# A change to a kernel

A Trainium2 kernel in raw Bass. Each change is traced through the code before it is run; then its result is given, and at the end why.

## The inputs

From the reference program:

~~~python
D_MODEL = 1024
BATCH = 1
SEQ = 512
DEPTH = 1
RWKV_HEADS = 8
RWKV_HEAD = 64
RWKV_W = RWKV_HEADS * RWKV_HEAD
DIFF_HEADS = 4
DIFF_QK = 64
DIFF_V = 2 * DIFF_QK
DIFF_W = DIFF_HEADS * DIFF_V
MIX_W = RWKV_W + DIFF_W
DECAY_LORA = 64
ICLR_LORA = 64
GATE_LORA = 160
RWKV_COLS = [RWKV_W, RWKV_W, RWKV_W, DECAY_LORA, ICLR_LORA, GATE_LORA]
SHIFT_COLS = sum(RWKV_COLS)
DIFF_COLS = [DIFF_HEADS * 2 * DIFF_QK, DIFF_HEADS * 2 * DIFF_QK, DIFF_W]
PROJ_W = SHIFT_COLS + sum(DIFF_COLS)
D_FF = 2816
FFN_RES = 0.5
Q_BLOCK = 128
NORM_EPS = 1e-6
GN_EPS = 64e-5
SUBLN_EPS = 1e-5
_first_inputs = first_inputs
_narrow_inputs = first_inputs
DEPTH_2 = 2
N_A_LAYERS = DEPTH_2 // 2
N_B_LAYERS = DEPTH_2 - N_A_LAYERS
EXPAND = 2
D_A = EXPAND * D_MODEL
POOL_WINDOWS = (2, 4, 8, 16)
N_POOL_GROUPS = len(POOL_WINDOWS)
POOL_GW = D_A // N_POOL_GROUPS
ATTN_PAIRS = ((128, 1), (512, 4), (2048, 16))
N_GROUPS = len(ATTN_PAIRS)
N_HEADS = 16
HEAD_DIM = D_MODEL // N_HEADS
BLK = 128
def setup_inputs(seed=0):
    out = dict(first_inputs(seed))
    for name, value in second_inputs(seed + 1).items():
        if name != "x":
            out[name + "_2"] = value
    for name, value in third_inputs(seed + 2).items():
        if name != "x":
            out[name + "_3"] = value
    return out
def setup_inputs(seed=0):
    import zlib
    import numpy as np
    out = dict(_drawn_inputs(seed))
    spreads = {}
    factors = {'mlstm_conv_b_3': 8.0}
    for name, (base, spread) in spreads.items():
        noise = np.random.default_rng([zlib.crc32(name.encode()), seed]).standard_normal(out[name].shape)
        drawn = base * np.exp(spread * noise) if base else spread * noise
        out[name] = __import__('jax').numpy.asarray(drawn.astype(out[name].dtype))
    for name, factor in factors.items():
        out[name] = (out[name] * factor).astype(out[name].dtype)
    return out
~~~

## The kernel

This version passes the check below. Parts that the changes do not touch are left out, as marked.

~~~python
import math
import concourse.bass as bass
from concourse import mybir
from concourse.alu_op_type import AluOpType as ALU
import numpy as np
from contextlib import ExitStack
F32 = mybir.dt.float32
F32R = mybir.dt.float32r
ACT = mybir.ActivationFunctionType
AX = mybir.AxisListType.X
P = 128
T = 512
D = 1024
KT = D // P
TT = T // P
# ... lines 16 to 155 left out
def together(attend, project):
    project = iter(project)
    for n in attend:
        for _ in range(n):
            next(project, None)
    for _ in project:
        pass
def pipeline(n, attend, project, following=()):
# ... lines 164 to 171 left out
    def __init__(self, nc, name, counts, step=1):
        self.sem, self.name, self.step, self.n = nc.alloc_semaphore(name), name, step, 0
        self.counts, self.at = counts.get(name, {}), {}
    def mark(self, *event, also=None):
        self.n += self.step
        for key in (event, also):
            if key:
                assert key not in self.at, (self.name, key)
                self.at[key] = self.n
        return self.sem, self.step
# ... lines 182 to 184 left out
    def latest(self):
        return self.sem, self.n
# ... lines 187 to 194 left out
class Kernel:
# ... lines 196 to 200 left out
        self.col_at, self.ncols, _ = column_plan()
        self.resident = sum(w for name, (_, w) in const_at.items() if name not in PASSING)
        self.bank = [nc.alloc_psum_tensor(f"bank{b}", [P, T], F32) for b in range(8)]
# ... lines 204 to 210 left out
        new = lambda name, shape, dt: kept.enter_context(self.nc.sbuf_tensor(f"{name}_{self.n_buffers}", [P, *shape], dt))
        return {name: tuple(new(f"{name}_{part}", shape, F32R) for part in ("hi", "lo")) if name in split
                else new(name, shape, F32) for name, shape in shapes.items()}
    def c(self, name, a=0, b=None):
        n0, w = self.const_at[name]
        return self.const[:, n0 + a:n0 + (w if b is None else b)]
# ... lines 217 to 258 left out
    def mm(self, out, w, rhs, start=True, stop=True):
        return self.pe.matmul(out, w, rhs, start=start, stop=stop, skip_group_check=True)
    def project(self, out, whi, wlo, rhi, rlo, first=True, last=True):
# ... lines 262 to 270 left out
    def transposes(self, bank, src, n=4):
# ... lines 272 to 274 left out
    def product(self, bank, lhs, rhs, first=True, last=True):
# ... lines 276 to 284 left out
    def plan_memory(self, kept):
        nc, new = self.nc, self.buffers
# ... lines 287 to 315 left out
        with ExitStack() as st:
# ... lines 317 to 319 left out
            with ExitStack() as st1:
                new(st1, keys=[4, T])
                rw.update(new(st1, ("lora_parts",), lora_parts=[3, T]))
            rw.update(new(st, AR=[2, 4, T], v=[4, T], gate=[4, T], masks=[6 * LC], reset=[T], rstd=[T], rt=[8],
                               less=[19], plast=[4, NCH], st=[16], lam=[8]))
            with ExitStack() as st1:
                self.mh = new(st1, ("h",), h=[KT, T])
                self.mh["pre"] = {"sq": rw["v"][:, 0:2, :], "acc": rw["v"][:, 2, :], "rstd": rw["rstd"]}
                rw.update(new(st1, raw=[2, T + 1]))
                with ExitStack() as st2:
                    self.da = new(st2, vT=[T], V=[2, TT, P], e=[2, T], pd=[T], pt=[TT, P], o=[T], sq=[T], rstd=[T])
                    self.da.update({"q": rw["gate"][:, 0:2, :], "k": rw["gate"][:, 2:4, :], "st": rw["st"], "lam": rw["lam"]})
                with ExitStack() as st2:
                    rw.update(new(st2, ED=[4, NCH, LC + 1], EG=[4, T]))
            rw["dif"], rw["tmp"] = self.mix[:, 0:2, :], self.mix[:, 2:4, :]
            rw["lora"] = rw["AR"][:, 0, 0:3, :]
            with ExitStack() as st1:
                rw.update(new(st1, bonus=[4, T]))
                with ExitStack() as st2:
                    tile = 4 * LC
                    b = new(st2, X=[tile], AK=[2, tile], RB=[2, tile], RK=[2, tile], BT=[2, tile], KT=[2, tile], VT=[2, tile], W=[2, tile],
                            pw_t=[tile], Ww=[tile], near=[tile], near_t=[tile], far=[tile], pw=[tile])
                    self.ch = {name: by_head(buf[:]) if len(buf.shape) == 2 else tuple(by_head(buf[:, n, :]) for n in (0, 1)) for name, buf in b.items()}
                with ExitStack() as st2:
                    self.mo = new(st2, ("parts",), parts=[4, T])
            for n, name in enumerate(("Wy", "Z", "U")):
                self.ch[name] = by_head(self.mix[:, n, 0:4 * LC])
            tiles = lambda buf: buf.rearrange("p a c t -> p (a c) t")
            self.mo["y"], post = tiles(rw["AR"]), tiles(rw["BK"])
            self.mo["post"] = {"rstd": post[:, 0, :], "sq": post[:, 1:3, :], "acc": post[:, 3, :]}
        with ExitStack() as st:
            self.po = new(st, ("act",), act=[16, T])
            with ExitStack() as st1:
                self.po.update(new(st1, ("pooled", "xs"), xs=[KT, T], u=[2, 16 + T], wa=[16 + T], wb=[16 + T], mean=[2, T], pooled=[4, T],
# ... lines 354 to 396 left out
    def pe_rms(self, tag, b):
        pe, s = self.pe, self.s
        for n in range(KT):
            pe.wait_ge(*s["squared"](tag, n))
            self.mm(self.bank[7][:], self.c("ones"), b["sq"][:, n % 2, :], n == 0, n == KT - 1).then_inc(*s["summed"].mark(tag, n))
    def act_rms(self, tag, src, b, eps, ready):
        act, s, sq, rstd = self.act, self.s, b["sq"], b["rstd"]
        for n in range(KT):
            act.wait_ge(*ready(n))
            if n >= 2:
                act.wait_ge(*s["summed"](tag, n - 2))
            act.activation(sq[:, n % 2, :], src[:, n, :], ACT.Square).then_inc(*s["squared"].mark(tag, n))
        self.act_log_and_exp()
        act.wait_ge(*s["summed"](tag, KT - 1))
        self.act_root(rstd[:], self.bank[7][:], 1.0 / D, eps, tag)
    def act_log_and_exp(self):
        self.act.preload_act_table_set("natural_log_exp_and_others")
    def act_root(self, out, mean_square, scale, eps, *tag):
        act, s = self.act, self.s
        act.activation(out, mean_square, ACT.Ln, bias=self.eps(eps), scale=scale).then_inc(*s["logged"].mark())
        act.wait_ge(*s["logged"].latest())
        act.activation(out, out, ACT.Exp, scale=-0.5).then_inc(*s["rooted"].mark(*tag))
# ... lines 419 to 460 left out
        dve.tensor_tensor(y[:, n, :], y[:, n, :], b["rstd"][:], ALU.mult).then_inc(*s["normed"].mark(tag, n))
# ... lines 462 to 468 left out
    def dve_h(self, tag, b, gain, h):
        dve, s, sq, rstd = self.dve, self.s, b["sq"], b["rstd"]
# ... lines 471 to 484 left out
            pool.tensor_tensor(h[1][:, n, :], b["sq"][:, 1, :], h[0][:, n, :].bitcast(F32),
                               ALU.subtract).then_inc(*s["pool_lo"].mark(tag, n))
# ... lines 487 to 491 left out
        bank = lambda part, u: self.bank[2 * (u % 3) + part][:]
# ... lines 493 to 543 left out
        for _ in range(n):
# ... lines 545 to 576 left out
        dve, s, sg, up, rstd, parts = self.dve, self.s, b["sg"], b["up"], b["pre"]["rstd"], b["act"]
# ... lines 578 to 588 left out
                dve.tensor_tensor(sg[:, u % 2, :], self.bank[2 * (u % 3)][:], rstd[:], ALU.mult).then_inc(*s["scaled"].mark(tag, 0, u))
# ... lines 590 to 594 left out
                dve.tensor_tensor(up[:], self.bank[2 * (u % 3) + 1][:], rstd[:], ALU.mult).then_inc(*s["scaled"].mark(tag, 1, u))
# ... lines 596 to 614 left out
    def act_parts(self, tag, src, parts, ready, n=KT):
# ... lines 616 to 655 left out
    def pe_qkv(self, tag, u, h, vT, coming=None, root=None, turn=None, banks=(2, 1)):
        pe, s = self.pe, self.s
        n, hi, lo = self.pe_slot()
        for part, bank in (("q", 0), ("k", banks[0]), ("v", 0)):
# ... lines 660 to 666 left out
            for k in range(0, KT, 2):
                if k:
                    yield
                if coming and u == 0 and part == "q":
                    for c in (k, k + 1):
                        pe.wait_ge(*s["dve_lo"](coming, c))
# ... lines 673 to 685 left out
        if u > 0:
            pe.wait_ge(*s["copied"](tag, "v", u - 1))
        elif banks[1] == banks[0]:
            pe.wait_ge(*s["copied"](tag, "k", 0))
# ... lines 690 to 704 left out
    def dve_qkv(self, tag, u, k, V, order=lambda ap: ap, split=lambda ap: ap, width=P, rstd=None, turn=None, banks=(2, 1)):
        dve, s, keys, values = self.dve, self.s, self.bank[banks[0]], self.bank[banks[1]]
        for part in ("q", "k", "v"):
            for n in range(3):
                yield
            if part == "k":
                dve.wait_ge(*s["projected"](tag, part, u))
                if rstd:
                    dve.tensor_tensor(k, keys[:], rstd[0][:], ALU.mult).then_inc(*s["copied"].mark(tag, "k", u))
                else:
                    dve.tensor_copy(split(k), order(keys[:])).then_inc(*s["copied"].mark(tag, "k", u))
# ... lines 716 to 719 left out
        if rstd and width == P:
            dve.tensor_tensor(V, values.rearrange("p (k c) -> p k c", c=P), rstd[1].unsqueeze(2).broadcast_to([P, TT, P]),
                              ALU.mult).then_inc(*s["copied"].mark(tag, "v", u))
        elif rstd:
            dve.tensor_tensor(V.rearrange("p k (a c) -> p k a c", a=2)[:, :, :, 0:HD], values.rearrange("p (k a c) -> p k a c", c=HD, a=2),
                              rstd[1].unsqueeze(2).unsqueeze(3).broadcast_to([P, TT, 2, HD]), ALU.mult).then_inc(*s["copied"].mark(tag, "v", u))
        elif width == P:
            dve.tensor_copy(V, values.rearrange("p (k c) -> p k c", c=P)).then_inc(*s["copied"].mark(tag, "v", u))
        else:
            dve.tensor_copy(V.rearrange("p k (a c) -> p k a c", a=2)[:, :, :, 0:HD],
                            values.rearrange("p (k a c) -> p k a c", c=HD, a=2)).then_inc(*s["copied"].mark(tag, "v", u))
    def diff_heads(self, attend, project, following, first=None):
# ... lines 732 to 736 left out
    def pe_mix_root(self):
        pre, lam, s = self.mh["pre"], self.da["lam"], self.s
# ... lines 739 to 741 left out
        self.mm(self.bank[4][:, 0:2], self.c("ones"), lam[:, 0:2]).then_inc(*s["summed"].mark("lam"))
    def pe_mix_turn(self):
        self.pe.wait_ge(*self.s["rooted"]("mixpre"))
        self.transposes(self.bank[3], self.rw["rstd"]).then_inc(*self.s["turned"].mark("rstd"))
# ... lines 746 to 752 stand in the diff
            pe.wait_ge(*s["act_step"]("lam"))
        def scores(i):
            W = (i + 1) * P
            if i:
                pe.wait_ge(*s["exped"]("d", head, i - 1))
            for c in (0, 1):
# ... lines 759 to 768 stand in the diff
            pe.wait_ge(*s["pt_moved"]("d", head, i))
# ... lines 770 to 778 stand in the diff
        first = project(0, 0)
        for n in range(KT):
            act.wait_ge(*s["x_done"]("f1", n))
            self.act_part("mixpre", self.mh["h"], n, "mix_pre_g")
            if n == 0:
                next(first)
            self.act_square("mixpre", pre, n, self.x[:, n, :], "pool_gathered")
        act.dma_start(self.rw["masks"][:], self.passing("rwkv")).then_inc(*s["rwkv_in"].mark())
        act.dma_start(self.rw["reset"][:], self.passing("reset")).then_inc(*s["reset_in"].mark())
        self.act_gathered_root("mixpre", pre, 1.0 / D, 1e-6)
        act.wait_ge(*s["summed"]("lam"))
# ... lines 790 to 792 left out
    def act_diff_part(self, head):
        self.act.wait_ge(*self.s["normed"]("d", head))
        self.act.activation(self.dparts[0][:, head, :], self.da["o"][:], ACT.Copy, scale=1.0 - LAM0).then_inc(*self.s["act_hi"].mark("d", head))
    def act_diff_attend(self, head, par):
        act, s, b = self.act, self.s, self.da
        sb, st = [self.bank[4], self.bank[5]], b["st"]
        def exps(i):
            W = (i + 1) * P
            scale = self.rw["rt"][:, i:i + 1]
            act.wait_ge(*s["masked"]("d", head, i))
# ... lines 803 to 828 stand in the diff
        added = self.dve_added("f1", self.f1["y"], self.f1["post"])
# ... lines 830 to 838 left out
        dve.memset(rw["raw"][:, :, 0:1], 0.0).then_inc(*step.mark())
        dve.memset(rw["lora"], 0.0).then_inc(*step.mark())
# ... lines 841 to 850 left out
        dve, s, rt, step = self.dve, self.s, self.rw["rt"], self.s["dve_step"]
# ... lines 852 to 855 left out
    def dve_diff_rest(self, head):
        dve, s = self.dve, self.s
        dve.wait_ge(*s["act_hi"]("d", head))
        dve.scalar_tensor_tensor(self.dparts[1][:, head, :], self.da["o"][:], 1.0 - LAM0, self.dparts[0][:, head, :].bitcast(F32), ALU.mult,
                                 ALU.subtract).then_inc(*s["dve_lo"].mark("d", head))
    def dve_diff_attend(self, head, par):
        dve, s, b = self.dve, self.s, self.da
        sb, st, lam, pd = [self.bank[4], self.bank[5]], b["st"], b["lam"], b["pd"]
        step = s["dve_step"]
        def weights(i):
            W = (i + 1) * P
            for c in (0, 1):
                dve.wait_ge(*s["scored"]("d", head, i, c))
                dve.tensor_tensor(sb[c][:, i * P:W], sb[c][:, i * P:W], self.c("causal"), ALU.add).then_inc(*step.mark())
                dve.wait_ge(*step.latest())
                dve.reduce_max(st[:, c:c + 1], sb[c][:, 0:W], AX).then_inc(*step.mark())
            dve.wait_ge(*step.latest())
            dve.tensor_scalar(st[:, 2:4], st[:, 0:2], self.rw["rt"][:, TT + i:TT + i + 1], None, ALU.mult).then_inc(*s["masked"].mark("d", head, i))
            dve.wait_ge(*s["exped"]("d", head, i))
            dve.reciprocal(st[:, 6:8], st[:, 4:6]).then_inc(*step.mark())
            dve.wait_ge(*step.latest())
            dve.tensor_tensor(st[:, 8:9], st[:, 7:8], lam[:, 5:6], ALU.mult).then_inc(*step.mark())
            dve.wait_ge(*step.latest())
            dve.tensor_scalar(pd[:, 0:W], b["e"][:, 0, 0:W], st[:, 6:7], None, ALU.mult).then_inc(*step.mark())
# ... lines 880 to 895 stand in the diff
    def pool_diff(self):
# ... lines 897 to 907 left out
    def pe_shifted(self, units):
        pe, s, h = self.pe, self.s, self.mh["h"]
        for u in units:
            n, half = SHIFTED.index(u), 0 if u == 14 else u % 2
            if half == 0:
                self.pair_slot = self.pe_slot()
            m, hi, lo = self.pair_slot
            pe.wait_ge(*(s["scaled"]("r", SHIFTED[n - 2]) if n >= 2 else s["copied"]("d", "k", 3) if n else s["moved"]("d", "v", 3)))
            for k in range(0, KT, 2):
                if k:
                    yield
                ins = self.project_slot(self.bank[2 * (n % 2)][:], hi, lo, KT * half + k, 2, h, k, k == 0, k == KT - 2)
            ins.then_inc(*s["projected"].mark("r", u, also=("slot", m) if half or u == 14 else None))
            yield
    def shifted_rows(self, u):
        return slice(0, 32 if u == 14 else P)
    def act_shifted(self, units):
        act, s, b = self.act, self.s, self.rw
        for u in units:
            j, rows = SHIFTED.index(u) % 2, self.shifted_rows(u)
            if u == 14 or u % 2 == 0:
                self.act_slot()
            for k in range(3):
                yield
            act.wait_ge(*s["scaled"]("r", u))
            act.activation(b["dif"][rows, j, :], b["raw"][rows, j, 0:T], ACT.Copy, scale=self.col("shift_mu", u)[rows]).then_inc(*s["moved"].mark("r", u))
            yield
    def dve_shifted(self, units):
        dve, s, b = self.dve, self.s, self.rw
        for u in units:
            n, rows = SHIFTED.index(u), self.shifted_rows(u)
            for k in range(3):
                yield
            dve.wait_ge(*s["projected"]("r", u))
            if n >= 2:
                dve.wait_ge(*s["copied"]("r", SHIFTED[n - 2]))
            dve.tensor_tensor(b["raw"][rows, n % 2, 1:T + 1], self.bank[2 * (n % 2)][rows, :], b["rstd"][rows, :], ALU.mult).then_inc(
                *s["scaled"].mark("r", u))
            if n and self.last_shifted != SHIFTED[n - 1]:
                self.dve_shift(SHIFTED[n - 1])
            yield
    def dve_shift(self, u):
        dve, s, b = self.dve, self.s, self.rw
        self.last_shifted = u
        j, rows = SHIFTED.index(u) % 2, self.shifted_rows(u)
        dst = b["lora"][:, u - 12, :] if u >= 12 else b["v"][:, u - 8, :] if u >= 8 else b["BK"][:, 1, u - 4, :] if u >= 4 else b["AR"][:, 1, u, :]
        dve.wait_ge(*s["moved"]("r", u))
        dve.scalar_tensor_tensor(dst[rows], b["raw"][rows, j, 1:T + 1], b["less"][rows, u:u + 1], b["dif"][rows, j, :], ALU.mult,
                                 ALU.add).then_inc(*s["copied"].mark("r", u))
# ... lines 957 to 969 stand in the diff
        for c in range(4):
            if c == 0:
                pe.wait_ge(*s["copied"]("d", "v", 3))
            elif c >= 2:
                pe.wait_ge(*s["moved"]("lw", c - 2))
            rows = slice(0, 64)
# ... lines 976 to 982 stand in the diff
            self.project(self.bank[4 + c][:], [hi[rows, c, :]], [lo[rows, c, :]], [up[0][rows, 0, :]], [up[1][rows, 0, :]]).then_inc(
                *s["projected"].mark("iclr", c))
        for c in range(4):
            pe.wait_ge(*(s["moved"]("gate", c - 2) if c >= 2 else s["moved"]("lw", c + 2)))
            self.project(self.bank[1 + 2 * (c % 2)][:], [hi[:, 4 + c, :], hi[0:32, 8 + c, :]], [lo[:, 4 + c, :], lo[0:32, 8 + c, :]],
                         [up[0][:, 1, :], up[0][0:32, 2, :]], [up[1][:, 1, :], up[1][0:32, 2, :]]).then_inc(
# ... lines 989 to 999 stand in the diff
        run = lambda *units: together((), self.act_shifted(units))
        def square(c):
            act.wait_ge(*s["copied"]("r", 4 + c))
            if c >= 2:
                act.wait_ge(*s["summed"]("kk", c - 2))
            act.activation(tmp[:, c % 2, :], k[:, c, :], ACT.Square, scale=self.col("rwkv_k_k", c)).then_inc(*s["squared"].mark("kk", c))
# ... lines 1006 to 1009 left out
        act.wait_ge(*s["copied"]("r", 14))
        act.activation(lora[0:64, 0, :], lora[0:64, 0, :], ACT.Tanh).then_inc(*s["act_step"].mark())
        act.activation(lora[:, 1:3, :], lora[:, 1:3, :], ACT.Sigmoid).then_inc(*s["act_step"].mark("lora"))
        act.wait_ge(*s["act_step"].latest())
        for n in range(3):
            act.copy(parts[0][:, n, :], lora[:, n, :]).then_inc(*s["act_hi"].mark("lora", n))
# ... lines 1016 to 1030 left out
        for c in range(4):
            act.wait_ge(*s["projected"]("gate", c))
            act.copy(b["gate"][:, c, :], self.bank[1 + 2 * (c % 2)][:]).then_inc(*s["moved"].mark("gate", c))
        self.act_log_and_exp()
        for c in range(4):
            act.activation(kk[:, c, :], kk[:, c, :], ACT.Ln).then_inc(*s["logged"].mark())
        act.wait_ge(*s["logged"].latest())
        act.activation(kk, kk, ACT.Exp, scale=-0.5).then_inc(*s["rooted"].mark("kk"))
        for c in range(4):
            if c < 2:
                act.wait_ge(*s["summed"]("kk", c + 2))
            else:
                act.wait_ge(*s["dve_step"]("k", c - 2))
            act.activation(tmp[:, c % 2, :], iclr[:, c, :], ACT.Identity, bias=b["less"][:, 15 + c:16 + c], scale=self.col("rwkv_k_a", c)).then_inc(
                *s["act_step"].mark("rate", c))
            if c == 1:
                run(0)
        for c in range(4):
            act.wait_ge(*s["dve_step"]("cum", c))
            act.activation(b["ED"][:, c, :, 1:LC + 1], b["EG"][:, c, :].rearrange("p (n l) -> p n l", l=LC), ACT.Exp, scale=LOG_DECAY).then_inc(
                *s["act_step"].mark("decay", c))
            act.wait_ge(*s["act_step"].latest())
# ... lines 1053 to 1059 stand in the diff
        r, kk, k, iclr, tmp, lora, parts = b["AR"][:, 1], b["AR"][:, 0], b["BK"][:, 1], b["BK"][:, 0], b["tmp"], b["lora"], b["lora_parts"]
        by_chunk = lambda ap: ap.rearrange("p (n l) -> p n l", l=LC)
        run = lambda *units: together((), self.dve_shifted(units))
        def rate(c):
            if c == 0:
                dve.wait_ge(*s["rooted"]("kk"))
            dve.scalar_tensor_tensor(kk[:, c, :], k[:, c, :], self.col("rwkv_k_k", c), kk[:, c, :], ALU.mult, ALU.mult).then_inc(*step.mark("kk", c))
            dve.wait_ge(*s["act_step"]("rate", c))
            dve.tensor_tensor(k[:, c, :], k[:, c, :], tmp[:, c % 2, :], ALU.mult).then_inc(*step.mark("k", c))
            dve.wait_ge(*step("kk", c))
            dve.tensor_tensor(iclr[:, c, :], kk[:, c, :], iclr[:, c, :], ALU.mult).then_inc(*step.mark("kk iclr", c))
        def scaled(c):
            if c >= 2:
                dve.wait_ge(*s["summed"]("rk", c - 2))
            dve.wait_ge(*s["copied"]("r", c))
            dve.scalar_tensor_tensor(tmp[:, c % 2, :], r[:, c, :], self.col("rwkv_r_k", c), k[:, c, :], ALU.mult, ALU.mult).then_inc(*step.mark("rk", c))
            dve.wait_ge(*s["act_step"]("growth", c))
            dve.wait_ge(*step.latest())
            for buf in (k, iclr):
                dve.tensor_tensor(buf[:, c, :], buf[:, c, :], b["EG"][:, c, :], ALU.mult).then_inc(*step.mark())
# ... lines 1080 to 1085 stand in the diff
            self.dve_rest("lora", lora, parts, n)
        run(6, 7)
        self.dve_shift(7)
        dve.memset(b["ED"][:, :, :, 0:1], 1.0).then_inc(*step.mark("ED"))
        dve.wait_ge(*s["dve_lo"].latest())
        for c in range(4):
            dve.wait_ge(*s["summed"]("kk", c))
            dve.tensor_scalar(kk[:, c, :], self.bank[4 + c][:], 1e-24, None, ALU.max).then_inc(*step.mark("floor", c))
# ... lines 1094 to 1100 left out
        run(1)
        rate(2)
        rate(3)
        run(2)
        scaled(0)
        run(3)
        scaled(1)
        run(8)
        scaled(2)
# ... lines 1110 to 1139 stand in the diff
        return tuple(self.rw[name][:, :, :, now].rearrange("p a c l -> p c a l") for name in ("AR", "BK"))
    def chunk_mask(self, n):
        return self.rw["masks"][:, n * LC:(n + 1) * LC].unsqueeze(1).broadcast_to([P, 4, LC])
    def pe_prepare(self, ci, par):
        pe, s, b, B = self.pe, self.s, self.ch, self.bank
        (ar, bk), ident, v = self.chunk_inputs(ci), self.chunk_mask(5), self.rw["v"][:, :, ci * LC:(ci + 1) * LC]
# ... lines 1146 to 1187 left out
        for n, out in enumerate((b["Wy"], b["Wy"], b["W"][par])):
            yield
            pe.wait_ge(*(s["chunk_dve"](("W", n - 1), ci) if n else s["moved"]("far", ci)))
            self.product(B[4], b["near"], y).then_inc(*done(("W", n)))
# ... lines 1192 to 1197 stand in the diff
        act, s, b, B = self.act, self.s, self.ch, self.bank
        moved = s["moved"]
        def copy(name, dst, src):
            act.wait_ge(*s["product"]("c", name, ci))
            act.copy(dst, by_head(src[:, 0:4 * LC])).then_inc(*moved.mark(name, ci))
        yield
        copy("2t", b["pw_t"], B[6])
        yield
        copy("4t", b["near_t"], B[6])
        yield
        copy("8t", b["pw_t"], B[6])
        yield
        copy("BT", b["BT"][par], B[5])
        yield
        copy("Wt", b["pw"], B[4])
        copy("KT", b["KT"][par], B[5])
        yield
        copy("far", b["near"], B[6])
        yield
        yield
        copy("VT", b["VT"][par], B[5])
        yield
        yield
    def dve_prepare(self, ci, par):
        dve, s, b, B = self.dve, self.s, self.ch, self.bank
        step = s["chunk_dve"]
        near_mask, near_t_mask, far_mask, strict_mask, upto, ident = (self.chunk_mask(n) for n in range(6))
        near, near_t, far, pw, Ww = (b[n] for n in ("near", "near_t", "far", "pw", "Ww"))
        def copy(name, dst, src):
            dve.wait_ge(*s["product"]("c", name, ci))
            dve.tensor_copy(dst, by_head(src[:, 0:4 * LC])).then_inc(*step.mark(name, ci))
        def masked(name, dst, src, mask):
            dve.tensor_tensor(dst, src, mask, ALU.mult).then_inc(*step.mark(name, ci))
        def grow(name):
            dve.wait_ge(*s["product"]("c", name, ci))
            dve.tensor_tensor(Ww, by_head(B[7][:, 0:4 * LC]), Ww, ALU.add).then_inc(*step.mark(name, ci))
        dve.wait_ge(*s["product"]("c", "BA", ci))
        masked("near", near, by_input(B[7])[:, :, 0, :], near_mask)
        dve.wait_ge(*s["product"]("c", "AB", ci))
        masked("near_t", near_t, by_head(B[6][:, 0:4 * LC]), near_t_mask)
        dve.wait_ge(*step("near", ci))
        dve.tensor_tensor(Ww, near, ident, ALU.add).then_inc(*step.mark("W0", ci))
        yield
        copy("2", pw, B[4])
        masked("far", far, by_input(B[7])[:, :, 0, :], far_mask)
        masked("RB", b["RB"][par], by_input(B[7])[:, :, 1, :], upto)
        yield
        copy("4", near, B[4])
        grow("grow2")
        dve.wait_ge(*s["product"]("c", "KA", ci))
        masked("AK", b["AK"][par], by_input(B[5])[:, :, 0, :], strict_mask)
        masked("RK", b["RK"][par], by_input(B[5])[:, :, 1, :], upto)
        yield
        grow("grow4")
        yield
        grow("grow8")
        yield
        yield
        for n, out in enumerate((b["Wy"], b["Wy"], b["W"][par])):
            yield
            dve.wait_ge(*s["product"]("c", ("W", n), ci))
            dve.tensor_tensor(out, by_head(B[4][:, 0:4 * LC]), Ww, ALU.add).then_inc(*step.mark(("W", n), ci))
        yield
    def pe_step(self, ci, par):
        pe, s, b, B = self.pe, self.s, self.ch, self.bank
        X, Z, U, ar = b["X"], b["Z"], b["U"], self.chunk_inputs(ci)[0]
# ... lines 1264 to 1268 left out
        if ci:
            pe.wait_ge(*s["chunk_dve"]("X", ci - 1))
# ... lines 1271 to 1297 left out
        step = s["chunk_dve"]
# ... lines 1299 to 1307 left out
        dve.tensor_tensor(b["X"], by_head(B[2][:, 0:4 * LC]), self.rw["plast"][:, :, ci:ci + 1].broadcast_to([P, 4, LC]), ALU.mult).then_inc(
            *step.mark("X", ci))
        yield 1
    def pe_rwkv_norm(self):
        pe, s, b = self.pe, self.s, self.norm_parts()
        slot = self.pe_slot()
        def head_sums(tag, c, src, ready, freed):
            pe.wait_ge(*ready)
            if freed:
                pe.wait_ge(*freed)
            self.mm(self.bank[6 + c % 2][:], self.c("headones"), src[:, c, :]).then_inc(*s["summed"].mark(tag, c))
# ... lines 1319 to 1339 left out
    def norm_parts(self):
        AR, BK = self.rw["AR"], self.rw["BK"]
# ... lines 1342 to 1362 left out
        dve, s, b, step = self.dve, self.s, self.norm_parts(), self.s["dve_step"]
# ... lines 1364 to 1375 left out
            dve.tensor_tensor(self.mix[:, c, :], dev[:, c, :], self.rw["gate"][:, c, :], ALU.mult).then_inc(*step.mark("mix", c))
# ... lines 1377 to 1535 left out
        dve, s, b, step, pad = self.dve, self.s, self.po, self.s["dve_step"], 16
# ... lines 1537 to 1603 left out
    def dve_layer_norm(self, tag, l, b, parts, gain=None, beside=()):
        dve, s, y, rstd = self.dve, self.s, b["y"], b["post"]["rstd"]
# ... lines 1606 to 1611 left out
        dve.wait_ge(*s["summed"](tag, "mean"))
        dve.tensor_scalar(rstd[:], self.bank[6][:], 1.0 / D, None, ALU.mult).then_inc(*s["dve_step"].mark())
# ... lines 1614 to 1635 left out
    def pe_dilated(self):
        b = self.dl
        project = lambda u: self.pe_qkv("g", u, b["xs"], b["vT"], "pox")
# ... lines 1639 to 1641 left out
    def pe_gates(self):
        pe, s, b = self.pe, self.s, self.dl
        for u in range(KT):
# ... lines 1645 to 1647 left out
            pe.wait_ge(*(s["moved"]("dg", u - 2) if u >= 2 else s["copied"]("g", "k", 23) if u else s["moved"]("g", "v", 23)))
# ... lines 1649 to 1654 left out
    def pe_dilated_attend(self, g, pair, par):
# ... lines 1656 to 1661 left out
        pe.wait_ge(*s["copied"]("g", "v", u))
        for first in range(0, TT, nt):
            for e in (0, 1):
# ... lines 1665 to 1669 left out
                for n in range(nt):
                    i = first + n
                    if g == 0 and i == 0:
                        self.mm(bank[:, 0:P], q[hp, 0:P], key[hp, 0:P])
                        ins = self.mm(bank[:, P:2 * P], q[hp, 0:P], key[hp, 0:P])
                    else:
                        keys = slice((i - 1) * P, (i + 1) * P) if g == 0 else slice(i * P, (i + 1) * P)
                        ins = self.mm(bank[:, n * kw:(n + 1) * kw], q[hp, i * P:(i + 1) * P], key[hp, keys])
# ... lines 1678 to 1684 stand in the diff
                yield 1 if g == 0 else 2
            for e in (0, 1):
                pe.wait_ge(*s["pt_moved"]("g", u, first, e))
                for n in range(nt):
# ... lines 1689 to 1691 left out
                    for z, (blk, kt) in enumerate(blocks):
                        ins = self.mm(out, b["PT"][:, e, blk * P:(blk + 1) * P], V[:, kt, e, :], z == 0, z == len(blocks) - 1)
# ... lines 1694 to 1700 left out
    def act_dilated(self):
        act, s, b = self.act, self.s, self.dl
        def project(u):
# ... lines 1704 to 1736 left out
    def act_gated_parts(self, c):
# ... lines 1738 to 1741 left out
        act.copy(b["parts"][0][:, c, :], b["gate"][:, c, :]).then_inc(*s["act_hi"].mark("do", c))
    def act_dilated_attend(self, g, pair, par):
# ... lines 1744 to 1746 left out
        for first in range(0, TT, nt):
            for e in (0, 1):
                act.wait_ge(*s["masked"]("g", u, first, e))
                act.activation(b["E"][:, e, :], b["S"][:, e, :], ACT.Exp).then_inc(*s["exped"].mark("g", u, first, e))
            if g == 2 and pair:
# ... lines 1752 to 1758 stand in the diff
                yield 1 if g == 0 else 2
        yield 1
# ... lines 1761 to 1765 left out
    def dve_dilated(self):
        dve, s, b = self.dve, self.s, self.dl
        def project(u):
# ... lines 1769 to 1775 left out
    def dve_gates(self):
        dve, s, b = self.dve, self.s, self.dl
        def multiply(u):
            dve.wait_ge(*s["moved"]("merged", u))
            dve.wait_ge(*s["moved"]("dg", u))
            dve.tensor_tensor(b["gate"][:, u, :], b["gate"][:, u, :], b["sg"][:, u % 2, :], ALU.mult).then_inc(*s["multiplied"].mark("dg", u))
# ... lines 1782 to 1792 left out
    def dve_dilated_attend(self, g, pair, par):
        dve, s, b, u, step = self.dve, self.s, self.dl, 8 * g + pair, self.s["dve_step"]
# ... lines 1795 to 1797 left out
        for first in range(0, TT, nt):
            for e in (0, 1):
                S, top = b["S"][:, e, :].rearrange("p (n k) -> p n k", k=kw), b["st"][:, e, 0:nt]
                if g == 0 and first == 0:
                    n1, _ = self.const_at["dist0a"]
# ... lines 1803 to 1811 left out
                dve.wait_ge(*step.latest())
                dve.tensor_tensor(S, S, top.unsqueeze(2).broadcast_to([P, nt, kw]), ALU.subtract).then_inc(*s["masked"].mark("g", u, first, e))
# ... lines 1814 to 1820 stand in the diff
                yield 1 if g == 0 else 2
            for e in (0, 1):
# ... lines 1823 to 1833 left out
        dve, s, b, step = self.dve, self.s, self.dl, self.s["dve_step"]
# ... lines 1835 to 1848 left out
        dve, s, b, step = self.dve, self.s, self.dl, self.s["dve_step"]
# ... lines 1850 to 1876 left out
    def act_merge(self, pair):
        act, s = self.act, self.s
        act.wait_ge(*s["turned"]("merged", pair))
        act.copy(permuted(self.dl["gate"][:, pair, :]), self.bank[3].rearrange("p (r a m) -> p r a m", r=4, a=4)).then_inc(
# ... lines 1881 to 2009 left out
        dve, s, b, l3, step = self.dve, self.s, self.se, self.l3, self.s["dve_step"]
# ... lines 2011 to 2053 left out
        dve, s, b, step, sel, iw = self.dve, self.s, self.se, self.s["dve_step"], self.l3["sel"], self.l3["iw"]
# ... lines 2055 to 2071 left out
        dve, step, sel, top = self.dve, self.s["dve_step"], self.l3["sel"], self.l3["top"][:]
# ... lines 2073 to 2081 left out
        dve, step, sel = self.dve, self.s["dve_step"], self.l3["sel"]
# ... lines 2083 to 2114 left out
        dve, s, b, step = self.dve, self.s, self.l3, self.s["dve_step"]
# ... lines 2116 to 2157 left out
    def act_mlstm_values(self):
        act, s, b, tmp = self.act, self.s, self.l3, self.ml["mub"][0][0:4]
# ... lines 2160 to 2180 left out
    def dve_mlstm_values(self, rounds):
        dve, s, b, c, step, r = self.dve, self.s, self.l3, self.ml, self.s["dve_step"], slice(0, 4)
        tmp, lf, total, one, z = c["mub"][0][r], c["hm"][r], c["thr"][0][r], c["rstd"][r], c["E"][r, 0, :]
        cs, nmu, arg, rstd = (b[name][r] for name in ("cs", "nmu", "arg", "rstd"))
# ... lines 2185 to 2272 left out
    def act_mlstm_heads(self):
# ... lines 2274 to 2280 left out
        def exps(hd, j):
            W, E, bias = T - j * P, c["E"][:, j % 2, :], b["ct"][:, j, hd:hd + 1]
            if j == 0:
                act.wait_ge(*s["dve_step"]("md", hd))
            if j >= 2:
                act.wait_ge(*s["mixed"]("m", hd, j - 2))
            elif hd:
                act.wait_ge(*s["mixed"]("m", hd - 1, j + 2))
            ins = act.activation(E[:, 0:P], c["md"][:, j, :], ACT.Exp, bias=bias)
            if W > P:
                ins = act.activation(E[:, P:W], c["mub"][hd % 2][:, (j + 1) * P:T], ACT.Exp, bias=bias)
            ins.then_inc(*s["exped"].mark("m", hd, j))
# ... lines 2293 to 2316 left out
    def dve_mlstm_heads(self, rounds):
        dve, s, b, c, step, hm = self.dve, self.s, self.l3, self.ml, self.s["dve_step"], self.ml["hm"]
# ... lines 2319 to 2327 left out
        def multiply(hd, j):
            W, E = T - j * P, c["E"][:, j % 2, 0:T - j * P]
# ... lines 2330 to 2431 left out
        dve.tensor_tensor(self.out_part(1, k), self.mix3[:, k, :], self.out_part(0, k).bitcast(F32), ALU.subtract).then_inc(*s["dve_lo"].mark("o3", k))
# ... lines 2433 to 2505 left out
    def act_dsa_attend(self, pair, par):
        act, s, b = self.act, self.s, self.ds
        def exps(i):
            W = (i + 1) * P
            for e in (0, 1):
                act.wait_ge(*s["masked"]("a", pair, i, e))
                act.activation(b["E"][:, e, 0:W], b["S"][:, e, 0:W], ACT.Exp, bias=b["st"][:, e, 1:2]).then_inc(*s["exped"].mark("a", pair, i, e))
# ... lines 2513 to 2530 left out
    def dve_dsa_attend(self, pair, par):
        dve, s, b, step, out = self.dve, self.s, self.ds, self.s["dve_step"], self.bank[3]
        def weights(i):
            W = (i + 1) * P
            for e in (0, 1):
                S, st = b["S"][:, e, 0:W], b["st"][:, e, :]
                dve.wait_ge(*s["scored"]("a", pair, i, e))
                if i:
                    dve.wait_ge(*s["exped"]("a", pair, i - 1, e))
                dve.scalar_tensor_tensor(S, self.bank[4 + e][:, 0:W], self.l3["rt"][:, i:i + 1], b["bias"][:, pair * 2 + e, T - W:T], ALU.mult,
                                         ALU.add).then_inc(*s["added"].mark("a", pair, i, e))
                dve.wait_ge(*s["added"].latest())
                dve.tensor_tensor(S, S, self.l3["sel"][:, i, 0:W], ALU.add).then_inc(*step.mark())
                dve.wait_ge(*step.latest())
                dve.reduce_max(st[:, 0:1], S, AX).then_inc(*step.mark())
                dve.wait_ge(*step.latest())
                dve.tensor_scalar(st[:, 1:2], st[:, 0:1], -1.0, None, ALU.mult).then_inc(*s["masked"].mark("a", pair, i, e))
# ... lines 2548 to 2629 left out
        dve, s, b, step = self.dve, self.s, self.f3, self.s["dve_step"]
        raw, cv, parts, rstd = b["raw"], b["cv"], b["act"], b["pre"]["rstd"]
        def conv(part, u, src, dst):
            c = u + FT * part
            dve.tensor_tensor(src[:, 2:], self.bank[2 * (u % 3) + part][:], rstd[:], ALU.mult).then_inc(*s["scaled"].mark("f3", part, u))
# ... lines 2635 to 2659 left out
                dve.tensor_tensor(parts[1][:, u, :], gated, parts[0][:, u, :].bitcast(F32), ALU.subtract).then_inc(*s["dve_lo"].mark(("f3", "act"), u))
# ... lines 2661 to 2695 left out
        for _ in rounds:
# ... lines 2697 to 2812 left out
~~~

## The check

Each version is built for the chip and then run in the instruction-level simulator with its race detector on. The run must end, and the outputs must be finite and agree with the reference within bounds. A version can fail by a data race, a semaphore race, a deadlock, NaN or inf, wrong values, a read of memory that it has not written, or a refusal by the build. The simulator fills memory that was never written with NaN and refuses most reads of bytes that still belong to an earlier tile.

## Change 1, to the kernel above

~~~diff
--- before.py
+++ after.py
@@ -746,7 +746,7 @@
     def pe_diff_attend(self, head, par):
         pe, s, b = self.pe, self.s, self.da
         q, k, V, sb = b["q"][:, par, :], b["k"][:, par, :], b["V"][:, par, :, :], [self.bank[4], self.bank[5]]
-        yield 3
+        yield 2
         pe.wait_ge(*s["moved"]("d", "q", head))
         pe.wait_ge(*s["copied"]("d", "v", head))
         if head == 0:
@@ -759,10 +759,13 @@
                 self.mm(sb[c][:, 0:W], q[c * HD:(c + 1) * HD, i * P:W], k[c * HD:(c + 1) * HD, 0:W]).then_inc(
                     *s["scored"].mark("d", head, i, c))
         scores(0)
+        if head:
+            self.pe_diff_sum(head - 1)
         yield 2
         for i in range(TT):
             if i + 1 < TT:
                 scores(i + 1)
+            yield 1
             pe.wait_ge(*s["weighed"]("d", head, i))
             self.transposes(self.bank[6], b["pd"], i + 1).then_inc(*s["turned"].mark("d", head, i))
             yield 1
@@ -770,9 +773,13 @@
             for n in range(i + 1):
                 ins = self.mm(self.bank[7][:, i * P:(i + 1) * P], V[:, n, :], b["pt"][:, n, :], n == 0, n == i)
             ins.then_inc(*s["mixed"].mark("d", head, i))
-        yield 2
+        if head == 3:
+            yield 1
+            self.pe_diff_sum(head)
+    def pe_diff_sum(self, head):
+        pe, s = self.pe, self.s
         pe.wait_ge(*s["squared"]("d", head))
-        self.mm(self.bank[6][:], self.c("ones"), b["sq"][:]).then_inc(*s["summed"].mark("d", head))
+        self.mm(self.bank[3][:], self.c("ones"), self.da["sq"][:]).then_inc(*s["summed"].mark("d", head))
     def act_diff(self):
         act, s, b, lam, pre = self.act, self.s, self.da, self.da["lam"], self.mh["pre"]
         project = lambda head, par: self.act_qkv("d", head, b["q"][:, par, :], b["vT"])
@@ -803,26 +810,36 @@
             act.activation(b["e"][:, 0, 0:W], sb[0][:, 0:W], ACT.Exp, bias=st[:, 2:3], scale=scale, accum_out=st[:, 4:5]).then_inc(*s["act_step"].mark())
             act.activation(b["e"][:, 1, 0:W], sb[1][:, 0:W], ACT.Exp, bias=st[:, 3:4], scale=scale, accum_out=st[:, 5:6]).then_inc(
                 *s["exped"].mark("d", head, i))
+        yield 2
+        exps(0)
         if head:
-            self.act_diff_part(head - 1)
-        yield 3
-        exps(0)
+            self.act_diff_root(head - 1)
         yield 2
         for i in range(TT):
+            yield 1
             act.wait_ge(*s["turned"]("d", head, i))
             act.copy(b["pt"][:, 0:i + 1, :], self.bank[6][:, 0:(i + 1) * P].rearrange("p (k c) -> p k c", c=P)).then_inc(
                 *s["pt_moved"].mark("d", head, i))
             if i + 1 < TT:
                 exps(i + 1)
+            if head and i == TT - 1:
+                self.act_diff_part(head - 1)
             yield 1
+        if head:
+            act.wait_ge(*s["dve_lo"]("d", head - 1))
         act.wait_ge(*s["mixed"]("d", head, TT - 1))
         act.copy(b["o"][:], self.bank[7][:]).then_inc(*s["moved"].mark("d", "o", head))
         act.wait_ge(*s["moved"].latest())
         act.activation(b["sq"][:], b["o"][:], ACT.Square).then_inc(*s["squared"].mark("d", head))
-        yield 2
-        self.act_log_and_exp()
+        if head == 3:
+            yield 1
+            self.act_diff_root(head)
+    def act_diff_root(self, head):
+        act, s = self.act, self.s
+        if head in (0, 3):
+            self.act_log_and_exp()
         act.wait_ge(*s["summed"]("d", head))
-        self.act_root(b["rstd"][:], self.bank[6][:], 1.0 / P, 1e-5, "d", head)
+        self.act_root(self.da["rstd"][:], self.bank[3][:], 1.0 / P, 1e-5, "d", head)
     def dve_diff(self):
         dve, s, b, rw, step = self.dve, self.s, self.da, self.rw, self.s["dve_step"]
         lam, at, less = b["lam"], self.col_at, rw["less"]
@@ -880,16 +897,23 @@
             dve.wait_ge(*step.latest())
             dve.scalar_tensor_tensor(pd[:, 0:W], b["e"][:, 1, 0:W], st[:, 8:9], pd[:, 0:W], ALU.mult, ALU.add).then_inc(
                 *s["weighed"].mark("d", head, i))
-        yield 3
+        yield 2
+        weights(0)
         if head:
-            self.dve_diff_rest(head - 1)
-        weights(0)
+            self.dve_diff_normed(head - 1)
         yield 2
         for i in range(TT):
+            yield 1
             if i + 1 < TT:
                 weights(i + 1)
+            if head and i == TT - 1:
+                self.dve_diff_rest(head - 1)
             yield 1
-        yield 2
+        if head == 3:
+            yield 1
+            self.dve_diff_normed(head)
+    def dve_diff_normed(self, head):
+        dve, s, b = self.dve, self.s, self.da
         dve.wait_ge(*s["rooted"]("d", head))
         dve.scalar_tensor_tensor(b["o"][:], b["o"][:], self.col("diff_subln_w"), b["rstd"][:], ALU.mult, ALU.mult).then_inc(
             *s["normed"].mark("d", head))
@@ -957,13 +981,13 @@
     def pe_rwkv(self):
         pe, s, b, up = self.pe, self.s, self.rw, self.rw["lora_parts"]
         run = lambda *units: together((), self.pe_shifted(units))
-        def head_sums(tag, c, ready):
+        def head_sums(tag, c, ready, bank):
             pe.wait_ge(*ready)
-            self.mm(self.bank[4 + c][:], self.c("headones"), b["tmp"][:, c % 2, :]).then_inc(*s["summed"].mark(tag, c))
+            self.mm(self.bank[bank][:], self.c("headones"), b["tmp"][:, c % 2, :]).then_inc(*s["summed"].mark(tag, c))
         run(4, 5, 6)
-        head_sums("kk", 0, s["squared"]("kk", 0))
+        head_sums("kk", 0, s["squared"]("kk", 0), 4)
         run(7)
-        head_sums("kk", 1, s["squared"]("kk", 1))
+        head_sums("kk", 1, s["squared"]("kk", 1), 5)
         for k in range(3):
             pe.wait_ge(*s["dve_lo"]("lora", k))
         n, hi, lo = self.pe_slot()
@@ -976,7 +1000,7 @@
             self.project(self.bank[1 + 2 * (c % 2)][:], [hi[rows, c, :]], [lo[rows, c, :]], [up[0][rows, 0, :]], [up[1][rows, 0, :]]).then_inc(
                 *s["projected"].mark("lw", c))
         for c in (2, 3):
-            head_sums("kk", c, s["squared"]("kk", c))
+            head_sums("kk", c, s["squared"]("kk", c), 4 + c)
         for c in range(4):
             pe.wait_ge(*s["dve_step"]("floor", c))
             rows = slice(64, P)
@@ -989,11 +1013,20 @@
                 *s["projected"].mark("gate", c, also=("slot", n) if c == 3 else None))
         run(0, 1, 2, 3, 8)
         for c in (0, 1):
-            head_sums("rk", c, s["dve_step"]("rk", c))
+            pe.wait_ge(*s["moved"]("gate", 2 + c))
+            head_sums("rk", c, s["dve_step"]("rk", c), 1 + 2 * c)
         run(9, 10)
+        pe.wait_ge(*s["rwkv_in"]())
+        pe.wait_ge(*s["dve_step"]("state"))
+        prepare, project = self.pe_prepare(0, 0), self.pe_shifted((11,))
+        for k in range(4):
+            next(prepare)
+            next(project)
         for c in (2, 3):
-            head_sums("rk", c, s["dve_step"]("rk", c))
-        run(11)
+            pe.wait_ge(*s["dve_step"]("bonus", c - 2))
+            head_sums("rk", c, s["dve_step"]("rk", c), 2 * c - 3)
+        for _ in prepare:
+            pass
     def act_rwkv(self):
         act, s, b = self.act, self.s, self.rw
         k, kk, iclr, tmp, lora, parts = b["BK"][:, 1], b["AR"][:, 0], b["BK"][:, 0], b["tmp"], b["lora"], b["lora_parts"]
@@ -1053,7 +1086,13 @@
             act.activation(b["EG"][:, c, :], b["EG"][:, c, :], ACT.Exp, scale=-LOG_DECAY).then_inc(*s["act_step"].mark("growth", c))
             if c == 1:
                 run(1)
-        run(2, 3, 8, 9, 10, 11)
+        run(2, 3, 8, 9, 10)
+        prepare, project = self.act_prepare(0, 0), self.act_shifted((11,))
+        for k in range(4):
+            next(prepare)
+            next(project)
+        for _ in prepare:
+            pass
         self.act_slot()
     def dve_rwkv(self):
         dve, s, b, step = self.dve, self.s, self.rw, self.s["dve_step"]
@@ -1080,6 +1119,10 @@
             dve.tensor_tensor(by_chunk(r[:, c, :]), by_chunk(r[:, c, :]), b["ED"][:, c, :, 1:LC + 1], ALU.mult).then_inc(*step.mark())
             dve.scalar_tensor_tensor(by_chunk(kk[:, c, :]), by_chunk(kk[:, c, :]), -1.0, b["ED"][:, c, :, 0:LC], ALU.mult, ALU.mult).then_inc(
                 *step.mark("inputs", c))
+        def bonus(c):
+            dve.wait_ge(*s["summed"]("rk", c))
+            dve.wait_ge(*s["copied"]("r", 8 + c))
+            dve.tensor_tensor(b["bonus"][:, c, :], self.bank[1 + 2 * (c % 2)][:], b["v"][:, c, :], ALU.mult).then_inc(*step.mark("bonus", c))
         self.dve_diff_rest(3)
         run(4, 5)
         for n in range(3):
@@ -1110,30 +1153,29 @@
         run(9)
         scaled(3)
         dve.tensor_copy(b["plast"][:], b["ED"][:, :, :, LC]).then_inc(*step.mark())
-        run(10, 11)
+        dve.memset(self.ch["X"], 0.0).then_inc(*step.mark("state"))
+        bonus(0)
+        run(10)
+        bonus(1)
+        dve.wait_ge(*s["rwkv_in"]())
+        prepare, project = self.dve_prepare(0, 0), self.dve_shifted((11,))
+        for k in range(4):
+            next(prepare)
+            next(project)
+        next(prepare)
         self.dve_shift(11)
-        for c in range(4):
-            dve.wait_ge(*s["summed"]("rk", c))
-            dve.wait_ge(*s["copied"]("r", 8 + c))
-            dve.tensor_tensor(b["bonus"][:, c, :], self.bank[4 + c][:], b["v"][:, c, :], ALU.mult).then_inc(*step.mark("bonus", c))
+        bonus(2)
+        bonus(3)
+        for _ in prepare:
+            pass
     def passing(self, name):
         n0, w = self.const_at[name]
         return self.dram["const"][:, n0:n0 + w]
     def pe_chunks(self):
-        pe, s = self.pe, self.s
-        pe.wait_ge(*s["rwkv_in"]())
-        pe.wait_ge(*s["dve_step"]("state"))
-        together((), self.pe_prepare(0, 0))
         pipeline(NCH, self.pe_step, self.pe_prepare)
     def act_chunks(self):
-        together((), self.act_prepare(0, 0))
         pipeline(NCH, self.act_step_of, self.act_prepare)
     def dve_chunks(self):
-        dve, s = self.dve, self.s
-        dve.wait_ge(*s["dve_step"].latest())
-        dve.memset(self.ch["X"], 0.0).then_inc(*s["dve_step"].mark("state"))
-        dve.wait_ge(*s["rwkv_in"]())
-        together((), self.dve_prepare(0, 0))
         pipeline(NCH, self.dve_step_of, self.dve_prepare)
     def chunk_inputs(self, ci):
         now = slice(ci * LC, (ci + 1) * LC)
@@ -1192,6 +1234,8 @@
             y = out
             if n == 1:
                 pe.wait_ge(*s["moved"]("KT", ci))
+                if ci == 0:
+                    pe.wait_ge(*s["copied"]("r", 11))
                 self.product(B[5], v, ident).then_inc(*done("VT"))
         yield
     def act_prepare(self, ci, par):
@@ -1678,7 +1722,7 @@
                 ins.then_inc(*s["scored"].mark("g", u, first, e))
             if g == 2 and pair >= 2:
                 self.pe_merge(pair - 2)
-            yield 3 if g == 0 else 5
+            yield 3 if g == 0 else 6
             for e in (0, 1):
                 pe.wait_ge(*s["exped"]("g", u, first, e))
                 self.transposes(self.bank[6 + e], b["E"][:, e, :]).then_inc(*s["turned"].mark("g", u, first, e))
@@ -1752,7 +1796,7 @@
                 self.act_merge_weights(pair - 1)
             if g == 2 and pair >= 2:
                 self.act_merge(pair - 2)
-            yield 3 if g == 0 else 5
+            yield 3 if g == 0 else 6
             for e in (0, 1):
                 act.wait_ge(*s["turned"]("g", u, first, e))
                 act.copy(b["PT"][:, e, :], self.bank[6 + e][:]).then_inc(*s["pt_moved"].mark("g", u, first, e))
@@ -1814,7 +1858,7 @@
                 dve.tensor_copy(of_head(e, first, slice(HD + 1, HD + 2)), top.unsqueeze(2)).then_inc(*step.mark())
             if g == 2 and pair:
                 self.dve_merge_weights(pair - 1)
-            yield 3 if g == 0 else 5
+            yield 3 if g == 0 else 6
             if g == 2 and pair:
                 self.dve_merge(pair - 1)
             for e in (0, 1):
~~~

### Trace

1. Hunks in order.
 - `pe_diff_attend`: yields become 2, 2, then two per `i`. The ones-product moves to `pe_diff_sum`, from bank 6 to bank 3, and runs after the next head's `scores(0)`.
 - ACT: the root moves to `act_diff_root` (bank 3) after `exps(0)`. `act_diff_part(head-1)` moves to `i == TT-1`. A `dve_lo` wait is added before `o` is rewritten. The table preload stays only for heads 0 and 3.
 - DVE: `dve_diff_normed(head-1)` follows `weights(0)`. The rest moves to `i == TT-1`.
 - `pe_rwkv`: `head_sums` takes a bank. The rk sums go to banks 1, 3, 1, 3. `pe_prepare(0,0)` is interleaved with shifted unit 11.
 - `act_rwkv` and `dve_rwkv`: the same interleave, `bonus(c)` spread out, and the memset of `ch["X"]` moved before `run(10)`.
 - The three `*_chunks` functions lose their prologue. `pe_prepare` gains a wait on `copied("r", 11)` for VT.
 - Dilated: `yield 5` becomes `yield 6` on three engines.

2. Diff yields. All three engines have 2, 2, then 2 per `i`, which makes 12, and head 3 has 13. One projected part takes four items: PE marks at items 4, 8 and 12, and DVE acts after three yields.
 - First trip: PE issues `scores(1)` at count 4 and transposes(0) at 5, which needs weighed(0) from DVE at count 2.
 - ACT copies pt at 5. PE mixes at 6.
 - Middle trip: DVE `weights(2)` at count 7 needs scored(2), issued by PE at 6, and exped(2), issued by ACT at 7 after turned(1), which PE gives at 7.
 - Last trip: PE transposes(3) at 11 need weighed(3) from DVE at 9. ACT item 12 waits for projected v, which PE issues before its wait on pt_moved(3).
 No cycle appears in the printed lines.

3. Can `o`, `sq` or `rstd` be overwritten early?
 - For head 1, ACT waits `dve_lo("d", 0)` before `act.copy(b["o"][:], ...)`. That increment follows `act_hi` and normed(0), so every reader of the old `o` is done.
 - `sq` is rewritten after ACT waited for summed(0) inside `act_diff_root(0)`.
 - `rstd` for head 1 is written after summed(1), which follows squared(1). That follows dve_lo(0), hence normed(0).
 All three close.

4. Bank 3 in the diff part. The earlier use is the turned `rstd`, and its reader is in left-out lines. `exps` uses `rw["rt"]`, and squared(0) comes after every `exps` of head 0. Sum(1) needs squared(1), behind ACT's wait on the Ln of sum(0). The later writer, lw at `bank[1 + 2*(c%2)]`, waits for `dve_lo("lora", k)`, which comes after ACT finished root(3). The printed qkv defaults name banks 0, 2 and 1. No conflict is visible.

5. Buffers `pd` and `pt`. DVE rewrites `pd` after exped(i+1), which ACT issues after turned(i), so PE has read it. ACT rewrites `pt` after turned(i), and those transposes sit behind mix(i-1) on PE. The Trainium skill's TensorE page says matmuls complete in program order, so this closes.

6. Banks of the rk sums. c=0 writes bank 1 after moved("gate", 2), the last gate product in bank 1. c=1 writes bank 3 after moved("gate", 3). c=2 gives 2*2-3 = 1 after bonus(0), and c=3 gives 3 after bonus(1). The reader uses `1 + 2*(c%2)`, that is 1, 3, 1, 3. `tmp[:, c%2]` is rewritten only after summed("rk", c-2). All match.

7. Order of the rwkv tail.
 - DVE's `scaled(2)` needs summed("rk", 0), which PE issues after unit 8 and before unit 9.
 - `scaled(3)` needs summed("rk", 1), issued before unit 9.
 - `bonus(0)` needs copied("r", 8), issued inside `run(9)`, and `bonus(1)` needs copied("r", 9), issued inside `run(10)`.
 - PE's rk 2 wait on bonus(0) is already satisfiable.
 - VT waits for copied("r", 11). DVE issues `dve_shift(11)` after its fifth prepare item, before the W items.
 No deadlock is seen.

8. Which bytes do the early `memset(self.ch["X"])` and `bonus(0)` write? In `plan_memory`, one `with ExitStack() as st1` holds `h=[KT, T]` (split into hi and lo), `raw`, and either `da` or `ED`/`EG`. That stack closes. The next `with ExitStack() as st1` allocates `bonus=[4, T]` and then the `ch` tiles. `new` enters `nc.sbuf_tensor` contexts, whose memory is freed on exit, and no surviving allocation comes between the two stacks. Both start at one offset S.
 - `h_hi`: 8*512*4 = 16384 bytes, S to S+16384.
 - `h_lo`: S+16384 to S+32768.
 - `raw`: 2*513*4 = 4104 bytes from S+32768.
 - `bonus`: 4*512*4 = 8192 bytes, S to S+8192, so `bonus[:, c]` lies on `h_hi[:, c, :]`.
 - `ch["X"]` begins at S+8192, on `h_hi[:, 4, :]`.
 The change leaves this plan untouched.

9. Is `h` still read at that time? `pe_shifted` takes `h = self.mh["h"]`, and `self.project_slot(..., h, k, ...)` reads it for every unit. Before the change, DVE ran `run(10, 11)` and `dve_shift(11)` ahead of the bonus writes. DVE had then waited for projected("r", 11), the last read of `h`, and the X memset came later still.
 Now DVE runs `run(9)`, `scaled(3)`, the `plast` copy, `dve.memset(self.ch["X"], 0.0)` and `bonus(0)`, all before `run(10)`.

10. Does any wait order those writes after PE's reads?
 - DVE has waited up to projected("r", 9) and summed("rk", 1), and both precede unit 10 on PE.
 - Unit 10 on PE waits only for scaled("r", 8) and its weight slot, with nothing about "state" or "bonus".
 - PE's `pe.wait_ge(*s["dve_step"]("state"))` comes after `run(9, 10)`.
 So the X memset on DVE and the moving-operand reads of `h_hi[:, 4, :]` by unit 10 are unordered, and so are `bonus(0)` and `h_hi[:, 0, :]`. The Trainium skill's architecture overview says engines synchronize only through semaphores. The question stays open as a race.

11. Unit 11 meets the same bytes again. PE reads all of `h` for it, interleaved with prepare(0). DVE's and ACT's prepare writes (`near`, `pw`, `pw_t` and others) land past `bonus` inside the old `h`, and X and bonus 0 and 1 already hold new data. Even a quiet schedule gives unit 11, the last v rows, a wrong projection.

12. Remaining hunks. The dilated yields change alike on three engines. `act_log_and_exp` kept at heads 0 and 3 leaves Ln and Exp in one set, with Copy and Square between. Neither looks harmful.

13. Ranking: the earliest fault is the unordered DVE write over `h` while PE projects unit 10, present on every schedule for lack of a wait. Wrong values from unit 11 would follow. The forecast is a report by the race detector. The one reservation is that the allocator's placement is inferred from the nested contexts.

Verdict before the run: it fails with a data race (chance of passing: 6 in 100).

### Result

The version failed with a data race.

~~~text
RaceCondition: Single-core race (core 0)
WRITE(X_19) without proper synchronization with prior op READ(h_hi_14) which is PE instruction #2396, but this WRITE is only synchronized with PE instructions through #2381.
Prior Instruction I-3172 :  PE Matmult out=[dt.float32@bank2_set:[[512, 128], [1, 512]]] in=[dt.float32r@h_hi_14_set+2048:[[4096, 128], [1, 512]], dt.float32r@slot_lo0_set+512:[[2048, 128], [1, 128]]] start_tensor_calc=False stop_tensor_calc=False tile_size=(128, 128) tile_position=(0, 0) 
Current Instruction I-19289 : DVE Memset out=[dt.float32@X_19_set:[[256, 128], [1, 256]]] mode=Const constant=0  update:S[dve_step]++1
~~~

## Trying a fix

Steps 8 to 11 found it. X_19 (I-19289) lies on `h_hi_14` from element 2048, which is `h_hi[:, 4, :]`; PE #2396 (I-3172) reads that into bank2, and DVE is ordered only through PE #2381. A repair must keep early chunk tiles and `bonus` off live `h`.

~~~diff
--- before.py
+++ after.py
@@ -332,4 +332,8 @@
                 with ExitStack() as st2:
                     rw.update(new(st2, ED=[4, NCH, LC + 1], EG=[4, T]))
+                with ExitStack() as st2:
+                    tile = 4 * LC
+                    early = new(st2, X=[tile], AK=[2, tile], RB=[2, tile], RK=[2, tile],
+                                pw_t=[tile], Ww=[tile], near=[tile], near_t=[tile], far=[tile], pw=[tile])
             rw["dif"], rw["tmp"] = self.mix[:, 0:2, :], self.mix[:, 2:4, :]
             rw["lora"] = rw["AR"][:, 0, 0:3, :]
@@ -337,7 +341,5 @@
                 rw.update(new(st1, bonus=[4, T]))
                 with ExitStack() as st2:
-                    tile = 4 * LC
-                    b = new(st2, X=[tile], AK=[2, tile], RB=[2, tile], RK=[2, tile], BT=[2, tile], KT=[2, tile], VT=[2, tile], W=[2, tile],
-                            pw_t=[tile], Ww=[tile], near=[tile], near_t=[tile], far=[tile], pw=[tile])
+                    b = {**early, **new(st2, BT=[2, tile], KT=[2, tile], VT=[2, tile], W=[2, tile])}
                     self.ch = {name: by_head(buf[:]) if len(buf.shape) == 2 else tuple(by_head(buf[:, n, :]) for n in (0, 1)) for name, buf in b.items()}
                 with ExitStack() as st2:
@@ -1154,8 +1156,7 @@
         scaled(3)
         dve.tensor_copy(b["plast"][:], b["ED"][:, :, :, LC]).then_inc(*step.mark())
+        dve.wait_ge(*step.latest())
         dve.memset(self.ch["X"], 0.0).then_inc(*step.mark("state"))
-        bonus(0)
         run(10)
-        bonus(1)
         dve.wait_ge(*s["rwkv_in"]())
         prepare, project = self.dve_prepare(0, 0), self.dve_shifted((11,))
@@ -1163,4 +1164,6 @@
             next(prepare)
             next(project)
+        bonus(0)
+        bonus(1)
         next(prepare)
         self.dve_shift(11)
~~~

Thirteen early tiles take 13312 bytes beside `h` and `raw`, over `da` and `ED`/`EG`, dead after `plast`; `da` took 20480, so the peak stays. `bonus(0)` and `bonus(1)` now follow projected("r", 11) and precede the fifth prepare item, so PE's rk waits can end. BT, KT, VT and W follow scaled("r", 11). The risk is a left-out prepare product or a late reader of the reused bytes. Chance of passing: 82 in 100.

The patched version passed the check.

The run confirms that no read of `h` now races with the early chunk tiles or `bonus`; the patched version was not run on a chip. The patch cures the fault. It gives up the early place of `bonus(0)` and `bonus(1)`, so rk sums 2 and 3 on PE now wait until DVE has passed projected("r", 11). The added `dve.wait_ge(*step.latest())` was not tested alone. The forecast's caution about prepare products rested on left-out lines.

## Why change 1 failed

The deciding rule, from the code and the message, is that a write that reuses bytes must be ordered after their last read and last write, here by a wait that covers PE's last read of `h`. The old order had it: `run(10, 11)` on DVE came before the bonus writes and the memset of `X`. A chip would be harmed (not run): PE waits for "state" before unit 11, which then reads zeros in part of `h`.

The trace in hindsight. The forecast was right, by the real cause. Steps 8 to 10 decided it: the shared offset, then the missing wait. The 8192 bytes and chunk 4 recount correctly and agree with the message.

Step 11 is false in "X and bonus 0 and 1 already hold new data". Only X is ordered before unit 11, through "state"; unit 11 likely waits for scaled("r", 9), which both bonus writes follow on DVE, and no printed wait puts them before its first reads.

Step 2's four items per part, step 4's reader of bank 3 and step 7's product order rest partly on left-out lines. The message settles step 13's reservation about placement. The second fault, wrong values from unit 11, is gone in the patched version: X and the other tiles written early leave `h`, and `bonus(0)` and `bonus(1)` follow DVE's wait for projected("r", 11).

To carry over. When a change moves a first write earlier in a kernel whose buffers come from nested allocation stacks, work out whose bytes that buffer reuses and find what orders it after the last read and the last write of the old tenant, on every engine.
